# A change to a kernel

A Trainium2 kernel in Tile for eight cores. Each change is traced through the code before it is run; then its result is given, and at the end why.

## The inputs

From the reference program:

~~~python
D_MODEL = 1024
BATCH = 1
SEQ = 1024
DEPTH = 1
CTX_LEN = 256
GRID_W = 64
N_MOD = 9
EPS = 1e-6
D_FF = 2816
ATTN_HEADS = 8
ATTN_KV_HEADS = 2
HEAD_DIM = 64
ROPE_AXIS_DIM = HEAD_DIM // 2
ROPE_THETA = 10000.0
BLOCK_Q = 128
GLA_HEADS = 4
GLA_DK = 64
GLA_DV = 128
GLA_RANK = 16
GLA_GATE_NORM = 16.0
GLA_CHUNK = 64
ATTN_Q_W = ATTN_HEADS * HEAD_DIM
ATTN_KV_W = ATTN_KV_HEADS * HEAD_DIM
GLA_K_W = GLA_HEADS * GLA_DK
GLA_V_W = GLA_HEADS * GLA_DV
N_BRANCH = 2
IN_SIZES = (ATTN_Q_W, ATTN_KV_W, ATTN_KV_W, GLA_K_W, GLA_K_W, GLA_V_W, GLA_V_W, 2 * GLA_RANK, N_BRANCH * D_MODEL)
IN_SPLITS = tuple(int(v) for v in np.cumsum(IN_SIZES)[:-1])
IN_WIDTH = int(sum(IN_SIZES))
kernel_name = "hybrid_gqa_gla_macaron_dit_layer"
_drawn_inputs = setup_float32
def setup_float32(seed: int = 0) -> dict:
    key = jax.random.key(0)
    ks = jax.random.split(key, 19)
    def nrm(k, shape, scale):
        return jax.random.normal(k, shape, jnp.float32) * scale
    D = D_MODEL
    return {
        "x": nrm(ks[0], (BATCH, SEQ, D), 1.0),
        "c": nrm(ks[1], (BATCH, D), 1.0),
        "ctx": nrm(ks[2], (BATCH, CTX_LEN, D), 1.0),
        "c_ctx": nrm(ks[3], (D,), 1.0),
        "w_mod": nrm(ks[4], (DEPTH, D, N_MOD * D), 0.5 * D ** -0.5),
        "b_mod": nrm(ks[5], (DEPTH, N_MOD * D), 0.02),
        "g_norm": 1.0 + nrm(ks[6], (DEPTH, 3, D), 0.02),
        "w_ffn_up": nrm(ks[7], (DEPTH, 2, D, 2 * D_FF), D ** -0.5),
        "w_ffn_down": nrm(ks[8], (DEPTH, 2, D_FF, D), D_FF ** -0.5),
        "w_in": nrm(ks[9], (DEPTH, D, IN_WIDTH), D ** -0.5),
        "g_q": 1.0 + nrm(ks[10], (DEPTH, HEAD_DIM), 0.02),
        "g_k": 1.0 + nrm(ks[11], (DEPTH, HEAD_DIM), 0.02),
        "w_decay": nrm(ks[12], (DEPTH, 2, GLA_RANK, GLA_K_W), GLA_RANK ** -0.5),
        "b_decay": nrm(ks[13], (DEPTH, 2, GLA_K_W), 0.1),
        "g_gla": 1.0 + nrm(ks[14], (DEPTH, GLA_DV), 0.02),
        "w_branch": nrm(ks[15], (DEPTH, N_BRANCH, ATTN_Q_W, D), ATTN_Q_W ** -0.5),
        "b_gate": nrm(ks[16], (DEPTH, N_BRANCH * D), 0.1),
        "w_out": nrm(ks[17], (DEPTH, D, D), D ** -0.5),
        "g_final": 1.0 + nrm(ks[18], (D,), 0.02),
    }
def setup_float32(seed=0):
    import zlib
    import numpy as np
    out = dict(_drawn_inputs(seed))
    spreads = {}
    factors = {'ctx': 5.422,
     'c_ctx': 4.585,
     'b_mod': 3.422,
     'g_norm': 8.0,
     'g_q': 8.0,
     'g_k': 8.0,
     'w_decay': 2.808,
     'b_decay': 8.0,
     'g_gla': 8.0,
     'b_gate': 8.0,
     'g_final': 2.904}
    for name, (base, spread) in spreads.items():
        noise = np.random.default_rng([zlib.crc32(name.encode()), seed]).standard_normal(out[name].shape)
        drawn = base * np.exp(spread * noise) if base else spread * noise
        out[name] = __import__('jax').numpy.asarray(drawn.astype(out[name].dtype))
    for name, factor in factors.items():
        out[name] = (out[name] * factor).astype(out[name].dtype)
    return out
def setup_inputs():
    return {k: jnp.asarray(v).astype(jnp.bfloat16) for k, v in setup_float32(0).items()}
~~~

## The kernel

This version passes the check below. Parts that the changes do not touch are left out, as marked.

~~~python
import contextlib
import itertools
import numpy as np
import ml_dtypes
import concourse.bass as bass
import concourse.tile as tile
from concourse import mybir
from concourse.replica_groups import get_cc_xor_peer_info
AF = mybir.ActivationFunctionType
OP = mybir.AluOpType
F32 = mybir.dt.float32
BF = mybir.dt.bfloat16
U8 = mybir.dt.uint8
AX = mybir.AxisListType
EPS = 1e-6
TOK = ("core_a", "core_b", "hbm")
G8 = [list(range(8))]
def input_shard_spec():
    return {
        "x": (None, ("core_a", "core_b"), None),
        "ctx": (None, ("core_a", "core_b"), None),
        "w_ffn_down": (None, None, "hbm", None),
    }
# ... lines 24 to 45 left out
        same = (i[:, None] // B) == (i[None, :] // B)
# ... lines 47 to 58 left out
def bc(ap, n, axis):
    a = ap.unsqueeze(axis)
    s = list(a.shape)
    s[axis] = n
    return a.to_broadcast(s)
def kernel(tc: tile.TileContext, ins: dict, outs: list) -> None:
    nc = tc.nc
    V, S, P, T = nc.vector, nc.scalar, nc.gpsimd, nc.tensor
# ... lines 67 to 70 left out
    SYNC = mybir.DependencyInfo(mybir.DependencyClass.Sync, mybir.DependencyReason.DATA)
    NOSYNC = mybir.DependencyInfo(mybir.DependencyClass.NoSync, mybir.DependencyReason.DATA)
    def order(first, then):
        tc.add_manual_dep(then.ins, first.ins.name, NOSYNC, reason="engine order")
    def table(name, after):
        t = S.preload_act_table_set(name)
        if after is not None:
            order(after, t)
        return t
    es = contextlib.ExitStack()
    with es:
        cp = es.enter_context(tc.tile_pool(name="const", bufs=1))
        ap0 = es.enter_context(tc.tile_pool(name="acts", bufs=1))
        wp = es.enter_context(tc.tile_pool(name="wts", bufs=8))
        phase = contextlib.ExitStack()
        es.enter_context(phase)
        def pools(tag):
            phase.close()
            return (phase.enter_context(tc.tile_pool(name="pa_" + tag, bufs=1, reuse_waits="tile")),
                    phase.enter_context(tc.tile_pool(name="wk_" + tag, bufs=2, reuse_waits="tile")))
        ap_, wk = pools("a")
        def mm(out, lhsT, rhs, start, stop, **kw):
            return T.matmul(out, lhsT, rhs, start=start, stop=stop, **kw)
        def mmk(out, lhsT, rhs, start, stop):
            return T.matmul(out, lhsT, rhs, start=start, stop=stop, skip_group_check=True)
        cpk = cp.tile([128, 3, 128], BF, name="cpk")
# ... lines 97 to 99 left out
        cr = cp.tile([42, 128], BF, name="cr")
# ... lines 101 to 104 left out
        wmA = ap_.tile([128, 8, 256], BF, name="wmA")
# ... lines 106 to 108 left out
        xs = ap_.tile([128, 2, 1024], BF, name="xs")
        cs = ap_.tile([64, 1024], BF, name="cs")
# ... lines 111 to 114 left out
        pr = cp.tile([33, 128], BF, name="pr")
        chain = []
        holds = []
        def wload(src, hold=None, eng=V):
            t = wp.tile([128, 4096], BF, tag="w")
            a, b = src.shape[1], src.shape[2]
            v = t[:, 0:a * b].rearrange("p (a b) -> p a b", a=a)
            if hold is not None:
                holds.append(eng.tensor_copy(t[0:1, 0:1], hold))
            dma = nc.sync.dma_start(out=v, in_=src)
            if len(chain) >= 2:
                tc.add_manual_dep(dma.ins, chain[-2].ins.name, SYNC, reason="at most two weight loads in flight")
            chain.append(dma)
            return v
        wup = [ins["w_ffn_up"][0, n].rearrange("(kt p) c -> p kt c", p=128) for n in range(2)]
        wdn = [ins["w_ffn_down"][0, n].rearrange("(ft p) d -> p ft d", p=128) for n in range(2)]
        UPS = [[(0, 2), (2, 3), (5, 3), (8, 3)], [(0, 4), (4, 4), (8, 3)]]
        DN = [(0, 4), (4, 4), (8, 3)]
        def upload(n, ci, hold=None, off=(0, 2816), eng=V):
            f0, nf = UPS[n][ci]
            return [wload(wup[n][:, :, bass.ds(half * 1408 + (o + f0 * 128), nf * 128)], hold, eng) for o in off]
        def pair_send(dst, src):
            with tc.collective(replica_groups=G8, alternate_barrier_sems=True, shared_outs=[dst], sems=1) as cc:
                (recv,) = cc.sems
                for arm in tc.SwitchCoreId([mybir.EngineType.Pool], n=128):
                    to = get_cc_xor_peer_info(arm.logical, 1)
                    cc.remote_dma(dst, src, remote_sem=recv, pid=to.peer_pid, routing_id=to.peer_routing_id,
                                  dma_engine_mask=to.peer_dma_mask)
                    cc.wait_inc(recv, bin(get_cc_xor_peer_info(arm.logical ^ 1, 1).peer_dma_mask).count("1"), acquire=[dst])
        ld1 = {0: []}
        for o in (0, 2816):
            t = wp.tile([128, 4096], BF, tag="w")
            ld1[0].append(t[:, 0:2048].rearrange("p (a b) -> p a b", a=8))
        def first(i, k0):
            return nc.sync.dma_start(out=ld1[0][i][:, k0:k0 + 4, :],
                                     in_=wup[0][:, k0:k0 + 4, bass.ds(half * 1408 + i * 2816, 256)])
        first(0, 0)
        onesb = cp.tile([128, 128], BF, name="onesb")
        V.memset(onesb[:], 1.0)
        onesD = cp.tile([128, 128], BF, name="onesD")
        V.memset(onesD[:], 1.0 / 1024)
        epsc = cp.tile([128, 1], F32, name="epsc")
        V.memset(epsc[:], EPS)
        identf = cp.tile([128, 128], F32, name="identf")
        V.tensor_copy(identf[:], identb)
        def rsq(out, x, scale, pre=None):
            a = S.activation(out, x, AF.Ln, scale=scale, bias=epsc[0:x.shape[0], 0:1])
            if pre is not None:
                order(pre, a)
            return S.activation(out, out, AF.Exp, scale=-0.5)
        prc = cp.tile([128, 57], F32, name="prc")
        modA = cp.tile([128, 2, 16], F32, name="modA")
        modB = cp.tile([128, 2, 56], F32, name="modB")
        bA = cp.tile([128, 2], F32, name="bA")
        sc = cp.tile([128, 2, 8], BF, name="sc")
        h0 = ap_.tile([128, 8, 160], BF, name="h0")
        def mcol(i, v):
            return modA[:, v, i * 8:(i + 1) * 8] if i < 2 else modB[:, v, (i - 2) * 8:(i - 1) * 8]
        def modpart(pp, w, nm, bias, out, tag):
            mp = pp.tile([128, nm, 2], F32, tag="st", bufs=2, name="mp" + tag)
# ... lines 175 to 177 left out
            mrow = ap_.tile([128, 2, nm], F32, name="mrow" + tag)
# ... lines 179 to 183 left out
            every = ap_.tile([128, 8, 2 * nm], F32, name="every" + tag)
# ... lines 185 to 188 left out
            def finish():
                V.tensor_copy(out[:].rearrange("p v (r m) -> p r v m", m=nm), every[:].rearrange("p r (v m) -> p r v m", v=2))
            return every, finish
        gs = cp.tile([128, 3, 2, 8], F32, name="gs")
        def mkgs(n):
            for v in range(2):
                V.scalar_tensor_tensor(gs[:, n, v, :], mcol(3 * n + 1, v), 1.0, prc[:, n * 8:(n + 1) * 8], OP.add, OP.mult)
        def modulate(wk, src, rs, n, Tk, out):
            for k in range(8):
                xh = wk.tile([128, Tk], F32, tag="xh", bufs=3)
                V.scalar_tensor_tensor(xh[:, 0:128], src[:, k, 0:128], gs[:, n, 0, k:k + 1], rs[:, 0:128], OP.mult, OP.mult)
                a = S.activation(out[:, k, 0:128], xh[:, 0:128], AF.Identity, bias=mcol(3 * n, 0)[:, k:k + 1])
                if Tk > 128:
                    V.scalar_tensor_tensor(xh[:, 128:Tk], src[:, k, 128:Tk], gs[:, n, 1, k:k + 1], rs[:, 128:Tk], OP.mult, OP.mult)
                    P.tensor_scalar(out[:, k, 128:Tk], xh[:, 128:Tk], mcol(3 * n, 1)[:, k:k + 1], None, OP.add)
            return a
        def glu(wk, pa, pb, act, f, sl):
            t = wk.tile([128, 320], F32, tag="sl", bufs=3, name="sl")
            w = t[:, 0:pa.shape[1]]
            a = S.activation(w, pa, AF.Silu)
            V.tensor_tensor(act[:, f, sl], w, pb, OP.mult)
            return a
        def fill(pp, n, tag, bufs):
            t = pp.tile([128, 512], F32, tag=tag, bufs=bufs, name="fill")
            for _ in range(n):
                mm(t[:], identb, wLw[:, 0:4, :].rearrange("p a b -> p (a b)"), True, True)
        def down(wk, pp, n, Tk, act, snd, rcv, part, own, fin, lag, consts=None, nb=5):
            wd = [wload(wdn[n][:, f0:f0 + nf, :], n3b[0:1, 0, 7, 0:1] if n and f0 == 0 else None) for f0, nf in DN]
            if consts is not None:
                consts()
            for d in range(8):
                pd = pp.tile([128, Tk], F32, tag="u", bufs=nb, name="pd")
                for f in range(11):
                    mm(pd[:], wd[f // 4][:, f % 4, d * 128:(d + 1) * 128], act[:, f, Tk:2 * Tk], f == 0, f == 10)
                part(d, pd[:], snd[:, d, :])
            pair_send(rcv[:], snd[:])
            with tc.manual_schedule(engines={mybir.EngineType.PE}):
                for d in range(8 + lag):
                    if d < 8:
                        acc = pp.tile([128, Tk], F32, tag="u", bufs=nb, name="acc")
                        for f in range(11):
                            mm(acc[:], wd[f // 4][:, f % 4, d * 128:(d + 1) * 128], act[:, f, 0:Tk], f == 0, f == 10)
                        own(d, acc[:])
                    if d >= lag:
                        fin(d - lag, rcv[:, d - lag, :])
        n1 = ap_.tile([128, 8, 320], BF, name="n1")
        act1 = ap_.tile([128, 11, 320], BF, name="act1")
        snd1 = ap_.tile([128, 8, 160], BF, name="snd1")
        rcv1 = ap_.tile([128, 8, 160], BF, name="rcv1")
        h1 = ap0.tile([128, 8, 160], F32, name="h1")
        n2 = ap0.tile([128, 8, 160], BF, name="n2")
        hg = cp.tile([128, 2, 8], F32, name="hg")
        with tc.psum_pool(name="ps1", bufs=1) as pp:
            with tc.manual_schedule(engines={mybir.EngineType.PE, mybir.EngineType.DVE, mybir.EngineType.Activation}):
                table("silu_and_others", None)
                ss = wk.tile([128, 3, 2], F32, tag="ss", bufs=1)
                V.memset(ss[:], 0.5)
                pt = pp.tile([128, 128], BF, tag="st", bufs=2, name="pt")
# ... lines 247 to 251 left out
                warm = pp.tile([128, 384], F32, tag="u", bufs=6, name="warm")
                def heat(n):
                    for _ in range(n):
                        mm(warm[:], identb, cpk[:].rearrange("p a b -> p (a b)"), True, True)
                heat(5)
                evA, finA = modpart(pp, lambda k, m: wmA[:, k, m * 128:(m + 1) * 128], 2, bA[:], modA, "A")
                for c in (1, 2, 3):
                    ld1[c] = upload(0, c, evA[0:1, 0, 0:1], eng=P)
                heat(1)
                xts = []
                for k in range(8):
                    if k % 3 == 0:
                        xts.append(pp.tile([128, 3, 320], BF, tag="u", bufs=6, name="xt"))
                for o in range(2):
                    for k in range(8):
                        T.transpose(xts[k // 3][:, k % 3, o * 128:o * 128 + 128], xs[:, o, k * 128:(k + 1) * 128], identb)
                for k in range(8):
                    T.transpose(xts[k // 3][:, k % 3, 256:320], cs[:, k * 128:(k + 1) * 128], identb[0:64, 0:64])
                heat(3)
                jk = wk.tile([128, 512], BF, tag="jk", bufs=2)
                jk2 = wk.tile([128, 512], BF, tag="jk", bufs=2)
                for j, s_ in enumerate((xs[:, 0, :], xs[:, 1, :], cs[:])):
                    n = s_.shape[0]
                    S.activation(jk[0:n], s_[:, 0:512], AF.Square, accum_out=ss[0:n, j, 0:1])
                    V.scalar_tensor_tensor(jk2[0:n], s_[:, 512:1024], 1.0, s_[:, 512:1024], OP.mult, OP.mult, accum_out=ss[0:n, j, 1:2])
# ... lines 277 to 279 left out
                n1p = ap_.tile([128, 8, 322], BF, name="n1p")
                rs1 = wk.tile([128, 3], F32, tag="rs1", bufs=1)
                def scaledtok(k):
                    xt = xts[k // 3][:, k % 3, :]
                    for v, sl in ((0, slice(0, 256)), (1, slice(256, 320))):
                        if k > 2:
                            V.tensor_scalar(n1p[:, k, sl], xt[:, sl], gs[:, 0, v, k:k + 1], None, OP.mult)
                        else:
                            S.activation(n1p[:, k, sl], xt[:, sl], AF.Copy, scale=gs[:, 0, v, k:k + 1])
# ... lines 289 to 295 left out
                ssh = wk.tile([128, 2, 3], BF, tag="ssh", bufs=1)
                ssf = wk.tile([128, 2, 3], F32, tag="ssf", bufs=1)
# ... lines 298 to 300 left out
                dg1 = wk.tile([128, 3, 2, 128], BF, tag="dg1", bufs=1)
# ... lines 302 to 304 left out
                for j in range(3):
                    nk = min(3, 8 - 3 * j)
                    S.copy(h0[:, 3 * j:3 * j + nk, 0:128], xts[j][:, 0:nk, 0:128])
                    V.tensor_copy(h0[:, 3 * j:3 * j + nk, 128:160], xts[j][:, 0:nk, 256:288])
                w = ld1[0]
                ps0 = [[pp.tile([128, 322], F32, tag="st" if fi * ab else "u", bufs=2 if fi * ab else 6, name="u")
                        for ab in range(2)] for fi in range(2)]
                rsp = pp.tile([128, 320], F32, tag="st", bufs=2, name="rsp")
                for k in (0, 3, 1, 2, 4, 5, 6, 7):
                    for fi in range(2):
                        for ab in range(2):
                            mm(ps0[fi][ab][:], w[ab][:, k, fi * 128:(fi + 1) * 128], n1p[:, k, :], k == 0, k == 7)
                    if k == 4:
                        for b in range(3):
                            n = 128 if b < 2 else 64
                            for i in range(2):
                                mm(rsp[:, b * 128:b * 128 + n], onesb[0:n, :], dg1[0:n, b, i, 0:n], i == 0, i == 1)
                rsb = wk.tile([128, 320], F32, tag="rsb", bufs=1)
                V.tensor_copy(rsb[:], rsp[:])
            def glu0(psa, psb, f):
                ws = wk.tile([128, 2, 2], F32, tag="ws", bufs=2)
                V.tensor_copy(ws[:, 0], psa[:, 320:322])
                V.tensor_copy(ws[:, 1], psb[:, 320:322])
                ta, tb = [wk.tile([128, 320], F32, tag="ta", bufs=4, name="ta") for _ in range(2)]
                V.tensor_tensor(ta[:], psa[:, 0:320], rsb[:], OP.mult)
                V.tensor_tensor(tb[:], psb[:, 0:320], rsb[:], OP.mult)
                av = act1[:, f, :].rearrange("p (o t) -> p o t", o=2)
                for v, (sl, dl) in enumerate(((slice(0, 256), slice(0, 128)), (slice(256, 320), slice(128, 160)))):
                    S.activation(ta[:, sl], ta[:, sl], AF.Silu, bias=ws[:, 0, v:v + 1])
                    a3, b3 = [t[:, sl].rearrange("p (o t) -> p o t", o=2) for t in (ta, tb)]
                    V.scalar_tensor_tensor(av[:, :, dl], b3, ws[:, 1, v:v + 1], a3, OP.add, OP.mult)
            for k in range(8):
                xt = xts[k // 3][:, k % 3, :]
                xh = wk.tile([128, 320], F32, tag="xh1", bufs=4, name="xh")
# ... lines 339 to 344 left out
            def const(arr, dt, name):
                h = nc.inline_tensor(arr, name=name)
                t = cp.tile(list(arr.shape), dt, name=name + "_sb")
                return t, h
# ... lines 349 to 351 left out
            ropet = cp.tile([128, 2, 128], F32, name="ropet")
            smh = nc.inline_tensor(smask, name="smask")
            smt = cp.tile([128, 4, 16], F32, name="smt")
            ggla = cp.tile([128, 128], BF, name="ggla")
            wdec = cp.tile([33, 2, 256], BF, name="wdec")
            order(last, P.memset(wdec[:], 0.0))
            rst = cp.tile([128, 4, 160], F32, name="rst")
# ... lines 359 to 361 left out
            rst2 = cp.tile([128, 4, 16], F32, name="rst2")
            order(last, P.memset(rst2[:], 1.0))
            P.memset(rst2[:, :, 0:1], 0.0)
            kva = ap0.tile([128, 8, 640], BF, name="kva")
            order(last, P.memset(kva[64:128, :, :], 1.0))
            qz = ap0.tile([128, 2, 2, 2, 128], BF, name="qz")
            order(last, P.memset(qz[:], 0.0))
            kc = ap0.tile([128, 2, 256], BF, name="kc")
            order(last, P.memset(kc[64:128, :, :], 1.0))
            vA = ap0.tile([128, 10, 2, 192], BF, name="vA")
            order(last, P.memset(vA[:], 1.0))
            wLw = cp.tile([128, 8, 128], BF, name="wLw")
            ident4 = cp.tile([128, 128, 4], BF, name="ident4")
            order(last, P.tensor_copy(ident4[:], bc(identb, 4, 2)))
            def late(out, in_, after=None):
                order(after or chain[-1], nc.sync.dma_start(out=out, in_=in_))
            def early_consts():
                late(out=pr[0:16, :], in_=ins["b_gate"][0, :].rearrange("(a b) -> a b", b=128))
                for i, g in enumerate(("g_q", "g_k")):
                    for j in range(2):
                        late(out=pr[16 + i:17 + i, j * 64:j * 64 + 64], in_=ins[g][0:1, :])
                late(out=pr[18:26, :], in_=ins["g_final"][:].rearrange("(a b) -> a b", b=128))
                late(out=pr[26:33, :], in_=ins["b_mod"][:, bass.ds(pid * 896 + 2048, 896)].rearrange("o (a b) -> (o a) b", b=128))
            def late_consts():
                late(out=mskt[:], in_=mskh[:])
                late(out=bdt[:], in_=bdh[:])
                late(out=ggla[:], in_=ins["g_gla"][0:1, :].to_broadcast([128, 128]))
                late(out=wdec[0:16, 0, :], in_=ins["w_decay"][0, 0])
                late(out=wdec[16:32, 1, :], in_=ins["w_decay"][0, 1])
                late(out=wdec[32:33, :, :], in_=ins["b_decay"][:, :, :])
                late(out=ropet[:].rearrange("p a b -> p (a b)"),
                                  in_=roph[bass.ds(pid, 1), :, :, :].rearrange("o p a b -> (o p) (a b)"))
                late(out=smt[:].rearrange("p a b -> p (a b)"),
                                  in_=smh[bass.ds(pid, 1), :, :].rearrange("o a b -> o (a b)").to_broadcast([128, 64]))
                late(out=wLw[:], in_=ins["w_in"][0].rearrange("(kt p) c -> p kt c", p=128)[:, :, 2304:2432])
            fin = []
            def between(ci):
                if ci == 0:
                    fin.append([wload(wmv[:, k0:k0 + 4, bass.ds(pid * 896 + 2048, 896)], act1[0:1, 0, 0:1]) for k0 in (0, 4)])
                    early_consts()
                if ci == 1:
                    pt2 = pp.tile([128, 128], BF, tag="st", bufs=2, name="pt2")
                    T.transpose(pt2[:, 0:33], pr[:, :], identb[0:33, 0:33])
                    V.tensor_copy(prc[:, 24:57], pt2[:, 0:33])
                if ci == 2:
                    fin.append(modpart(pp, lambda k, m: fin[0][k // 4][:, k % 4, m * 128:(m + 1) * 128], 7, prc[:, 50:57], modB, "B"))
            last = None
            for ci, (f0, nf) in enumerate(UPS[0]):
                w = ld1[ci] if ci in ld1 else upload(0, ci)
                if ci == 0:
                    for fi in range(2):
                        glu0(ps0[fi][0], ps0[fi][1], fi)
                else:
                    for fi in range(nf):
                        early = f0 + fi == 2
                        src = n1p if early else n1
                        ps = [pp.tile([128, src.shape[2]], F32, tag="u", bufs=6, name="u") for _ in range(2)]
                        for ab in range(2):
                            for k in range(8):
                                mm(ps[ab][:], w[ab][:, k, fi * 128:(fi + 1) * 128], src[:, k, :], k == 0, k == 7)
                        if early:
                            glu0(ps[0], ps[1], 2)
                            continue
                        last = glu(wk, ps[0][:], ps[1][:], act1, f0 + fi, slice(0, 320))
                between(ci)
            fin[1][1]()
            mkgs(1)
            mkgs(2)
            for v in range(2):
                V.tensor_scalar(hg[:, v, :], mcol(2, v), 0.5, None, OP.mult)
            pre = table("natural_log_exp_and_others", last)
        wi = ins["w_in"][0].rearrange("(kt p) c -> p kt c", p=128)
        hgs = ap_.tile([128, 8, 160], F32, name="hgs")
        n2p = ap_.tile([128, 8, 162], BF, name="n2p")
        V.tensor_copy(n2p[:, :, 160], mcol(3, 0))
        V.tensor_copy(n2p[:, :, 161], mcol(3, 1))
        h2 = ap0.tile([128, 8, 128], F32, name="h2")
        h2f = h2[:].rearrange("p a b -> p (a b)")
        kf = h2f[:, 0:160]
        vf = h2f[:, 160:480].rearrange("p (a b) -> p a b", a=2)
        gf = h2f[:, 480:960].rearrange("p (a b) -> p a b", a=3)
        wsh = cp.tile([128, 7, 2], F32, name="wsh")
        low = ap0.tile([33, 160], BF, name="low")
        V.memset(low[32:33, :], 1.0)
        with tc.psum_pool(name="ps1b", bufs=1) as pp:
            st2 = pp.tile([128, 160], F32, tag="st", bufs=1, name="st2")
            sq2 = []
            def scaled(d, out, in_, g):
                if d % 2:
                    S.activation(out, in_, AF.Copy, scale=g)
                else:
                    V.tensor_scalar(out, in_, g, None, OP.mult)
            def part1(d, a, out):
                scaled(d, out[:, 0:128], a[:, 0:128], hg[:, 0, d:d + 1])
                scaled(d, out[:, 128:160], a[:, 128:160], hg[:, 1, d:d + 1])
            def own1(d, a):
                V.scalar_tensor_tensor(h1[:, d, 0:128], a[:, 0:128], hg[:, 0, d:d + 1], h0[:, d, 0:128], OP.mult, OP.add)
                V.scalar_tensor_tensor(h1[:, d, 128:160], a[:, 128:160], hg[:, 1, d:d + 1], h0[:, d, 128:160], OP.mult, OP.add)
            def stat2(d):
                mm(st2[:], onesD[:], sq2[d][:], d == 0, d == 7)
            def fin1(d, r):
                V.tensor_tensor(h1[:, d, :], h1[:, d, :], r, OP.add)
                sq2.append(wk.tile([128, 160], BF, tag="sqd", bufs=5, name="sq"))
                S.activation(sq2[d][:], h1[:, d, :], AF.Square)
                for v, sl in ((0, slice(0, 128)), (1, slice(128, 160))):
                    P.tensor_scalar(hgs[:, d, sl], h1[:, d, sl], gs[:, 1, v, d:d + 1], None, OP.mult)
                S.copy(n2p[:, d, 0:160], hgs[:, d, :])
                if d < 4:
                    stat2(d)
            down(wk, pp, 0, 160, act1, snd1, rcv1, part1, own1, fin1, 4, late_consts, nb=4)
            wA = wload(wi[:, :, 512:1024])
            wB = wload(wi[:, :, 1024:1280])
            pa_ = pp.tile([128, 3, 162], F32, name="pkv")
            pb_ = pp.tile([128, 3, 162], F32, name="pqk")
            pl = pp.tile([128, 162], F32, name="pl")
            with tc.manual_schedule(engines={mybir.EngineType.PE}):
                for k in range(8):
                    for j in range(2):
                        mmk(pa_[:, j, :], wA[:, k, j * 128:(j + 1) * 128], n2p[:, k, :], k == 0 and j == 0, k == 7)
                    mm(pl[:], wLw[:, k, :], n2p[:, k, :], k == 0, k == 7)
                    mmk(pa_[:, 2, :], wB[:, k, 0:128], n2p[:, k, :], False, k == 7)
                    mmk(pb_[:, 0, :], wB[:, k, 128:256], n2p[:, k, :], k == 0, k == 7)
                    for j in range(2):
                        mmk(pb_[:, 1 + j, :], wA[:, k, 256 + j * 128:384 + j * 128], n2p[:, k, :], False, k == 7)
                    for d in {0: (4,), 1: (5, 6), 2: (7,)}.get(k, ()):
                        stat2(d)
            rs2 = ap0.tile([128, 160], F32, name="rs2")
            rsq(rs2[:], st2[:], 1.0, pre)
            for k in range(8):
                xh = wk.tile([128, 160], F32, tag="xh", bufs=3)
# ... lines 492 to 494 left out
            LAT, CTX = slice(0, 128), slice(128, 160)
# ... lines 496 to 501 left out
            lw = wk.tile([32, 160], F32, tag="lw", bufs=1)
# ... lines 503 to 507 left out
        ap_, wk = pools("b")
        kvp = ap_.tile([64, 2, 2, 160], BF, name="kvp")
        stp = ap_.tile([128, 520], F32, name="stp")
        stpb = stp[:, 0:512].bitcast(BF)
        sta = ap_.tile([128, 8, 520], F32, name="sta")
        QK = ap_.tile([128, 2, 2, 160], BF, name="QK")
        gvl = ap_.tile([128, 512], BF, name="gvl")
        gvc = ap_.tile([32, 512], BF, name="gvc")
        qT = ap_.tile([128, 2, 4, 128], BF, name="qT")
        P.memset(qT[64:128], 0.0)
        A = ap_.tile([128, 2, 2, 128], BF, name="A")
        sgg = ap_.tile([128, 512], F32, name="sgg")
        gates = ap_.tile([128, 16, 128], BF, name="gates")
        aT = ap_.tile([128, 4, 128], BF, name="aT")
        glT = ap_.tile([128, 4, 128], BF, name="glT")
        mT = ap_.tile([128, 8, 128], BF, name="mT")
        with tc.psum_pool(name="ps2", bufs=1) as pp, tc.manual_schedule(engines={mybir.EngineType.PE}):
            def tt(shape=(128, 512), dt=F32, name="t", tag="f"):
                return pp.tile(list(shape), dt, tag=tag, bufs=2, name=name)
            def hn_sq(src, n, tag):
                sq = wk.tile([128, n], BF, tag="hsq" + tag, bufs=1)
                S.activation(sq[:], src, AF.Square)
                return sq
            def hn_st(sq, n):
                st = tt((128, n), name="st")
                mm(st[:], blkb, sq[:], True, True)
                return st
            def hn_out(src, st, n, gcol, tag):
                t = wk.tile([128, n], F32, tag="hrs" + tag, bufs=1)
                ex = rsq(t[:], st[:], 1.0 / 64)
                o = wk.tile([128, n], BF, tag=tag, bufs=1)
                V.scalar_tensor_tensor(o[:], src, gcol, t[:], OP.mult, OP.mult)
                return o, ex
            def adv(g, n=None):
                for _ in (itertools.islice(g, n) if n else g):
                    pass
# ... lines 544 to 546 left out
            def wgate(c4, hold=None):
                return wload(wi[:, :, 2336 + c4 * 512:2336 + (c4 + 1) * 512], hold)
# ... lines 549 to 551 left out
            def qmm():
                for p_ in range(4):
                    for k in range(8):
                        mm(pQ[:, p_, :], wQ[:, k, p_ * 128:(p_ + 1) * 128], n2[:, k, 0:128], k == 0, k == 7)
                    yield
            def longmm(out, lhs, w):
                for k in range(8):
                    mm(out, lhs(k), w[:, k, :], k == 0, k == 7)
                    yield
            q_ = qmm()
            adv(q_, 1)
            stk = hn_st(sqk, 160)
            kn, kx = hn_out(kf, stk, 160, prc[:, 41:42], "kn")
            adv(q_, 2)
            prt = tt((128, 128), name="prt")
            mm(prt[:], rotb, kn[:, 0:128], True, True)
            t1 = wk.tile([128, 128], F32, tag="t1", bufs=1)
            V.tensor_tensor(t1[:], kn[:, 0:128], ropet[:, 0, :], OP.mult)
            t2 = wk.tile([128, 128], F32, tag="t2", bufs=1)
            V.tensor_tensor(t2[:], prt[:], ropet[:, 1, :], OP.mult)
            for g in range(2):
                sl = slice(g * 64, g * 64 + 64)
                for v, ts in enumerate((LAT, CTX)):
                    P.tensor_scalar(kvp[:, 1, g, ts], vf[sl, 0, ts], wsh[sl, 1, v:v + 1], None, OP.add)
                S.copy(kvp[:, 0, g, 128:160], kn[sl, 128:160])
                V.tensor_tensor(kvp[:, 0, g, 0:128], t1[sl, :], t2[sl, :], OP.add)
            with tc.collective(replica_groups=G8, alternate_barrier_sems=True, shared_outs=[kva[0:64]], sems=1) as cc:
                (recv,) = cc.sems
                inc = cc.remote_dma_broadcast_einops(kva[0:64], kvp[:].rearrange("p a b c -> p (a b c)"), remote_sem=recv,
                                                     repeat="R p f -> S p R f")
                cc.wait_inc(recv, inc, acquire=[kva[0:64]])
            adv(q_)
            la = ap_.tile([128, 4, 160], F32, name="la")
            mn = ap_.tile([128, 4, 160], F32, name="mn")
            for d in range(2):
                pz = tt((128, 2, 160), name="pz", tag="s2")
                for pr_ in range(2):
                    mm(pz[:, pr_, :], wdec[:, d, pr_ * 128:(pr_ + 1) * 128], low[:], True, True)
                S.activation(la[:, 2 * d:2 * d + 2, :], pz[:], AF.Abs)
                V.tensor_scalar(mn[:, 2 * d:2 * d + 2, :], pz[:], 0.0, None, OP.min)
            pv = tt(name="pv", tag="s1")
            v_ = longmm(pv[:], lambda k: n2[:, k, 0:128], wC)
            pQf = pQ[:].rearrange("p a b -> p (a b)")
# ... lines 595 to 601 left out
            G = ap_.tile([128, 4, 160], F32, name="G")
# ... lines 603 to 615 left out
            q1 = wk.tile([128, 4, 128], F32, tag="q1", bufs=1)
            V.tensor_tensor(q1[:], qn[:].rearrange("p (a b) -> p a b", a=4), bc(ropet[:, 0, :], 4, 1), OP.mult)
            q2 = wk.tile([128, 4, 128], F32, tag="q2", bufs=1)
# ... lines 619 to 627 left out
            for j in range(2):
                P.tensor_scalar(QK[:, 0, j, 0:128], gf[:, 1 + j, 0:128], wsh[:, 4 + j, 0:1], 0.125, OP.add, OP.mult)
            FX = mn
            V.tensor_copy(FX[:, 0:2, :], G[:, 0:2, :])
            V.tensor_tensor(FX[:, 2:4, :], G[:, 2:4, :], la[:, 2:4, :], OP.subtract)
            L = stp[:, 512:520].rearrange("p (a b) -> p a b", a=2)
            V.tensor_copy(L[:, 0, :], G[:, :, 127])
            V.tensor_copy(L[:, 1, :], G[:, :, 159])
            Ls = wk.tile([128, 2, 4], F32, tag="Ls", bufs=1)
            V.tensor_scalar(Ls[:], L, 1.0 / 16, None, OP.mult)
            pg = tt(name="pg", tag="po")
            adv(longmm(pg[:], lambda k: n2[:, k, 0:128], wG))
            hb = cp.tile([128, 16], F32, name="hb")
            V.tensor_scalar(hb[:], prc[:, 24:40], 0.5, None, OP.mult)
            tas = []
            def gate(c4):
                w = wgs[c4]
                for fp in range(2):
                    pgt = tt((128, 2, 128), name="pgt", tag="s2")
                    for fi in range(2):
                        for k in range(8):
                            f = fp * 2 + fi
# ... lines 650 to 658 left out
            E = wk.tile([128, 2, 2, 160], F32, tag="E", bufs=1)
# ... lines 660 to 663 left out
            kS = wk.tile([128, 2, 2, 160], BF, tag="kS", bufs=1)
            for d in (1, 0):
                V.tensor_tensor(kS[:, d], QK[:, 1], E[:, d], OP.mult)
            kN = wk.tile([128, 4, 128], BF, tag="kN", bufs=1)
            kNc = wk.tile([32, 4, 128], BF, tag="kNc", bufs=1)
            def ktrans():
                pT = tt((128, 4, 128), BF, name="pT")
                pTc = tt((32, 4, 128), BF, name="pTc")
                for d in (1, 0):
                    for pr_ in range(2):
                        T.transpose(pT[:, d * 2 + pr_, :], kS[:, d, pr_, 0:128], identb)
                        T.transpose(pTc[:, d * 2 + pr_, :], kS[:, d, pr_, 128:160], identb)
                V.tensor_copy(kN[:], pT[:])
                V.tensor_copy(kNc[:], pTc[:])
            kvv = kva[:].rearrange("p r (a g t) -> p r a g t", a=2, g=2)
            vc = wk.tile([64, 2, 256], BF, tag="vc", bufs=1)
# ... lines 680 to 682 left out
            def vtrans(t5):
                pv_ = tt((128, 5, 2, 64), BF, name="pv", tag="po")
                for tj in range(5):
                    t = t5 * 5 + tj
                    for g in range(2):
                        src = kvv[0:64, t, 1, g, 0:128] if t < 8 else vc[:, g, (t - 8) * 128:(t - 7) * 128]
                        T.transpose(pv_[:, tj, g, :], src, identb[0:64, 0:64])
                S.copy(vA[:, t5 * 5:t5 * 5 + 5, :, 64:128], pv_[:])
            mxc = wk.tile([128, 8, 3], F32, tag="mxc", bufs=1)
            mx = wk.tile([128, 8], F32, tag="mx", bufs=1)
# ... lines 693 to 707 left out
            def pass2(g):
                po = pp.tile([128, 2, 2, 128], F32, tag="po", bufs=2, name="po")
                qg = qT[:, g].rearrange("p a b -> p (a b)")
                pes = {}
                for t in range(11):
                    if t < 10:
# ... lines 714 to 716 left out
                        pes[t] = wk.tile([128, 4, 128], BF, tag="pe", bufs=3, name="pe")
# ... lines 718 to 724 left out
                rcs = [wk.tile([128, 2, 128], F32, tag="rc%d" % e, bufs=1, name="rc") for e in range(2)]
# ... lines 726 to 731 left out
            EQ = wk.tile([128, 2, 2, 128], F32, tag="EQ", bufs=1)
            def level(lv):
                B = 128 >> lv
                h = B // 2
                pa = [tt((128, 2, 128)) for _ in range(2)]
                if B > 1:
                    D = wk.tile([128, 4, 128], F32, tag="D", bufs=4)
# ... lines 739 to 742 left out
                    Ex = wk.tile([128, 4, 128], BF, tag="Ex")
# ... lines 744 to 746 left out
                    LV = wk.tile([128, 4, 128], BF, tag="LV")
                    Lv = LV[:].rearrange("p a (n b) -> p a n b", b=B)
                    Qv = QK[:].rearrange("p a b t -> p (a b) t")[:, :, 0:128].rearrange("p a (n b) -> p a n b", b=B)
                    W = P if lv > 2 else V
# ... lines 751 to 754 left out
                else:
                    q2x = wk.tile([128, 2, 128], BF, tag="q2x", bufs=1)
# ... lines 757 to 769 left out
            def pg_(n):
                for _ in range(n):
                    adv(p0, 1)
                    adv(g123, 1)
# ... lines 774 to 790 left out
            th = wk.tile([128, 512], F32, tag="th", bufs=1)
# ... lines 792 to 827 left out
            Lq = wk.tile([128, 4, 16], F32, tag="Lq", bufs=1)
# ... lines 829 to 831 left out
            Pq = wk.tile([128, 4, 16], F32, tag="Pq", bufs=1)
# ... lines 833 to 836 left out
            cf = wk.tile([128, 4, 16], F32, tag="cf", bufs=1)
            S.activation(cf[:], Lq[:], AF.Exp, scale=1.0 / 16)
            cfb = wk.tile([128, 4, 16], BF, tag="cfb", bufs=1)
# ... lines 840 to 842 left out
            def comb():
                for i in range(4):
                    for s0 in range(0, 16, 4):
                        dg = wk.tile([128, 128, 4], BF, tag="dg", bufs=4)
                        V.tensor_tensor(dg[:], ident4[:], bc(cfb[:, i, s0:s0 + 4], 128, 1), OP.mult)
                        for s_ in range(s0, s0 + 4):
                            sg = (1 if s_ < 8 else 0) if i < 2 else (0 if s_ < 8 else 1)
                            mm(S0p[:, i, :], dg[:, :, s_ - s0], stv[:, s_ % 8, sg, i, :], s_ == 0, s_ == 15)
                        yield
# ... lines 852 to 869 left out
            S0 = wk.tile([128, 4, 128], BF, tag="S0", bufs=1)
# ... lines 871 to 878 left out
            gss = wk.tile([128, 4], F32, tag="gss", bufs=1)
            gjk = wk.tile([128, 4, 128], BF, tag="gjk", bufs=1)
# ... lines 881 to 883 left out
            gn = wk.tile([128, 4, 128], BF, tag="gn", bufs=1)
# ... lines 885 to 887 left out
            def ya(k, *hfs):
                for hf in hfs or range(2):
                    for dd in range(4):
                        d = hf * 4 + dd
                        mmk(pya[hf][:, dd, :], wbr[0][:, k, d * 128:(d + 1) * 128], aT[:, k, :], k == 0 and dd == 0, k == 3)
            def ygla():
# ... lines 894 to 898 left out
                for hf in range(2):
# ... lines 900 to 904 left out
                    m = wk.tile([128, 4, 128], BF, tag="m", bufs=4, name="m1")
# ... lines 906 to 923 left out
            for hf in range(2):
                m = wk.tile([128, 4, 128], BF, tag="m", bufs=4, name="m0")
                V.scalar_tensor_tensor(m[:], gates[:, hf * 4:hf * 4 + 4, :], 1.0, pya[hf][:], OP.add, OP.mult)
                V.tensor_tensor(mT[:, hf * 4:hf * 4 + 4, :], m1s[hf][:], m[:], OP.add)
            hm = cp.tile([128, 8], F32, name="hm")
            V.tensor_scalar(hm[:], mcol(5, 0), 0.5, None, OP.mult)
            st3 = pp.tile([128, 128], F32, tag="s1", bufs=2, name="st3")
            pws = []
            sqs = []
            def stat(d):
                mm(st3[:], onesD[:], sqs[d][:], d == 0, d == 7)
            def pwmm(d, ks):
                if len(pws) == d:
                    pws.append(tt((128, 128), name="pw", tag=("po", "s2", "f")[d % 3]))
                for k in ks:
                    mm(pws[d][:], wo[k // 4][:, k % 4, d * 128:(d + 1) * 128], mT[:, k, :], k == 0, k == 7)
            for d in range(3):
                pwmm(d, range(4))
            for d in range(8):
                pwmm(d, range(4 if d < 3 else 0, 8))
                V.scalar_tensor_tensor(h2[:, d, :], pws[d][:], hm[:, d:d + 1], h1[:, d, 0:128], OP.mult, OP.add)
                sq = wk.tile([128, 128], BF, tag="sqd", bufs=4)
# ... lines 946 to 954 left out
            rs3 = cp.tile([128, 128], F32, name="rs3")
            rsq(rs3[:], st3[:], 1.0)
        ap_, wk = pools("c")
        act2 = ap_.tile([128, 11, 256], BF, name="act2")
        n3b = ap_.tile([128, 2, 8, 128], BF, name="n3b")
        n3 = n3b[:, 0]
        snd2 = ap_.tile([128, 8, 128], BF, name="snd2")
        rcv2 = ap_.tile([128, 8, 128], BF, name="rcv2")
        oa = ap_.tile([128, 2, 8, 512], BF, name="oa")
        hg2 = cp.tile([128, 8], F32, name="hg2")
        V.tensor_scalar(hg2[:], mcol(8, 0), 0.5, None, OP.mult)
        with tc.psum_pool(name="ps5", bufs=1) as pp:
# ... lines 967 to 969 left out
            def part2(d, a, out):
                scaled(d, out, a, hg2[:, d:d + 1])
            h3p = ap_.tile([128, 8, 128], F32, name="h3p")
            def own2(d, a):
                V.scalar_tensor_tensor(h3p[:, d, :], a, hg2[:, d:d + 1], h2[:, d, :], OP.mult, OP.add)
            def tail2(d):
                ssp, pso = fin2
                sq, hT = hts[d]
                mm(ssp[:], sq[:], onesb[:, 0:1], d == 0, d == 7)
                T.transpose(pso[d // 4][:, (d % 4) * 128:(d % 4 + 1) * 128], hT[:], identf[:])
            hts = []
            def fin2_(d, r):
                if d == 0:
                    fin2.append(pp.tile([128, 1], F32, name="ssp"))
                    fin2.append([pp.tile([128, 512], F32, name="pso%d" % i) for i in range(2)])
                h3 = wk.tile([128, 128], F32, tag="h3", bufs=3)
                V.tensor_tensor(h3[:], h3p[:, d, :], r, OP.add)
                sq = wk.tile([128, 128], BF, tag="sq", bufs=3)
# ... lines 988 to 993 left out
                hT = wk.tile([128, 128], F32, tag="hT", bufs=3)
# ... lines 995 to 1001 left out
            for ci, (f0, nf) in enumerate(UPS[1]):
                w = upload(1, ci)
                for o, sl in ((0, slice(0, 128)), (1, slice(128, 256))) if ci == 0 else ((None, slice(0, 256)),):
                    for fi in range(nf):
                        ps = pp.tile([128, 2, sl.stop - sl.start], F32, tag="u", bufs=5, name="u")
# ... lines 1007 to 1013 left out
            rf = wk.tile([128, 1], F32, tag="rf", bufs=1)
            ssp, pso = fin2
            rsq(rf[:], ssp[:], 1.0 / 1024, pre)
            ob = ap_.tile([128, 1024], BF, name="ob")
# ... lines 1018 to 1038 left out
~~~

## The check

Each version is built for the chip and then run in the instruction-level simulator with its race detector on. The run must end, and the outputs must be finite and agree with the reference within bounds. A version can fail by a data race, a semaphore race, a deadlock, NaN or inf, wrong values, a read of memory that it has not written, or a refusal by the build. The simulator fills memory that was never written with NaN and refuses most reads of bytes that still belong to an earlier tile. Tile gives a tile its slot at its first write; tiles of one tag take their slots in the order in which the code first writes them, while other ready work may be reordered; a deadlock over slots is found when the kernel is built. The race detector takes semaphore waits and drains, with what follows from them, as order. Queue order serves between TensorE's matmuls and transposes, except in the row-tile case below; on another engine it does not order a compute instruction's write after an earlier compute instruction's read, whatever the distance. It also counts as data races, when nothing orders them, two engines on one PSUM bank and 32-partition quadrant, reads included; two matmuls from different row tiles of one tiling mode into one bank and quadrant; and two Pool instructions in which different Q7 cores both read or both write the same 16 partitions, the cores being counted from each operand's start partition. A wait on an engine's compute instruction covers its earlier compute instructions. Most reads of SBUF or PSUM bytes last written under another tensor's name are refused, padding included.

## Change 1, to the kernel above

~~~diff
--- before.py
+++ after.py
@@ -249,7 +249,7 @@
                 V.tensor_copy(bA[:], pt[:, 16:18])
                 V.tensor_copy(prc[:, 0:24], pt[:, 18:42])
                 table("natural_log_exp_and_others", None)
-                warm = pp.tile([128, 384], F32, tag="u", bufs=6, name="warm")
+                warm = pp.tile([128, 384], F32, tag="pa", name="warm")
                 def heat(n):
                     for _ in range(n):
                         mm(warm[:], identb, cpk[:].rearrange("p a b -> p (a b)"), True, True)
@@ -261,7 +261,7 @@
                 xts = []
                 for k in range(8):
                     if k % 3 == 0:
-                        xts.append(pp.tile([128, 3, 320], BF, tag="u", bufs=6, name="xt"))
+                        xts.append(pp.tile([128, 3, 320], BF, tag=("pa", "pb", "u")[k // 3], bufs=(1, 1, 4)[k // 3], name="xt"))
                 for o in range(2):
                     for k in range(8):
                         T.transpose(xts[k // 3][:, k % 3, o * 128:o * 128 + 128], xs[:, o, k * 128:(k + 1) * 128], identb)
@@ -307,7 +307,7 @@
                     S.copy(h0[:, 3 * j:3 * j + nk, 0:128], xts[j][:, 0:nk, 0:128])
                     V.tensor_copy(h0[:, 3 * j:3 * j + nk, 128:160], xts[j][:, 0:nk, 256:288])
                 w = ld1[0]
-                ps0 = [[pp.tile([128, 322], F32, tag="st" if fi * ab else "u", bufs=2 if fi * ab else 6, name="u")
+                ps0 = [[pp.tile([128, 322], F32, tag="st" if fi * ab else "u", bufs=2 if fi * ab else 4, name="u")
                         for ab in range(2)] for fi in range(2)]
                 rsp = pp.tile([128, 320], F32, tag="st", bufs=2, name="rsp")
                 for k in (0, 3, 1, 2, 4, 5, 6, 7):
@@ -415,7 +415,7 @@
                     for fi in range(nf):
                         early = f0 + fi == 2
                         src = n1p if early else n1
-                        ps = [pp.tile([128, src.shape[2]], F32, tag="u", bufs=6, name="u") for _ in range(2)]
+                        ps = [pp.tile([128, src.shape[2]], F32, tag="u", bufs=4, name="u") for _ in range(2)]
                         for ab in range(2):
                             for k in range(8):
                                 mm(ps[ab][:], w[ab][:, k, fi * 128:(fi + 1) * 128], src[:, k, :], k == 0, k == 7)
@@ -430,21 +430,20 @@
             for v in range(2):
                 V.tensor_scalar(hg[:, v, :], mcol(2, v), 0.5, None, OP.mult)
             pre = table("natural_log_exp_and_others", last)
-        wi = ins["w_in"][0].rearrange("(kt p) c -> p kt c", p=128)
-        hgs = ap_.tile([128, 8, 160], F32, name="hgs")
-        n2p = ap_.tile([128, 8, 162], BF, name="n2p")
-        V.tensor_copy(n2p[:, :, 160], mcol(3, 0))
-        V.tensor_copy(n2p[:, :, 161], mcol(3, 1))
-        h2 = ap0.tile([128, 8, 128], F32, name="h2")
-        h2f = h2[:].rearrange("p a b -> p (a b)")
-        kf = h2f[:, 0:160]
-        vf = h2f[:, 160:480].rearrange("p (a b) -> p a b", a=2)
-        gf = h2f[:, 480:960].rearrange("p (a b) -> p a b", a=3)
-        wsh = cp.tile([128, 7, 2], F32, name="wsh")
-        low = ap0.tile([33, 160], BF, name="low")
-        V.memset(low[32:33, :], 1.0)
-        with tc.psum_pool(name="ps1b", bufs=1) as pp:
-            st2 = pp.tile([128, 160], F32, tag="st", bufs=1, name="st2")
+            wi = ins["w_in"][0].rearrange("(kt p) c -> p kt c", p=128)
+            hgs = ap_.tile([128, 8, 160], F32, name="hgs")
+            n2p = ap_.tile([128, 8, 162], BF, name="n2p")
+            V.tensor_copy(n2p[:, :, 160], mcol(3, 0))
+            V.tensor_copy(n2p[:, :, 161], mcol(3, 1))
+            h2 = ap0.tile([128, 8, 128], F32, name="h2")
+            h2f = h2[:].rearrange("p a b -> p (a b)")
+            kf = h2f[:, 0:160]
+            vf = h2f[:, 160:480].rearrange("p (a b) -> p a b", a=2)
+            gf = h2f[:, 480:960].rearrange("p (a b) -> p a b", a=3)
+            wsh = cp.tile([128, 7, 2], F32, name="wsh")
+            low = ap0.tile([33, 160], BF, name="low")
+            V.memset(low[32:33, :], 1.0)
+            st2 = pp.tile([128, 160], F32, tag="st", bufs=2, name="st2")
             sq2 = []
             def scaled(d, out, in_, g):
                 if d % 2:
@@ -464,16 +463,19 @@
                 sq2.append(wk.tile([128, 160], BF, tag="sqd", bufs=5, name="sq"))
                 S.activation(sq2[d][:], h1[:, d, :], AF.Square)
                 for v, sl in ((0, slice(0, 128)), (1, slice(128, 160))):
-                    P.tensor_scalar(hgs[:, d, sl], h1[:, d, sl], gs[:, 1, v, d:d + 1], None, OP.mult)
-                S.copy(n2p[:, d, 0:160], hgs[:, d, :])
+                    V.tensor_scalar(n2p[:, d, sl], h1[:, d, sl], gs[:, 1, v, d:d + 1], None, OP.mult)
+                    if d % 2:
+                        S.activation(hgs[:, d, sl], h1[:, d, sl], AF.Copy, scale=gs[:, 1, v, d:d + 1])
+                    else:
+                        P.tensor_scalar(hgs[:, d, sl], h1[:, d, sl], gs[:, 1, v, d:d + 1], None, OP.mult)
                 if d < 4:
                     stat2(d)
             down(wk, pp, 0, 160, act1, snd1, rcv1, part1, own1, fin1, 4, late_consts, nb=4)
             wA = wload(wi[:, :, 512:1024])
             wB = wload(wi[:, :, 1024:1280])
-            pa_ = pp.tile([128, 3, 162], F32, name="pkv")
-            pb_ = pp.tile([128, 3, 162], F32, name="pqk")
-            pl = pp.tile([128, 162], F32, name="pl")
+            pa_ = pp.tile([128, 3, 162], F32, tag="pa", name="pkv")
+            pb_ = pp.tile([128, 3, 162], F32, tag="pb", name="pqk")
+            pl = pp.tile([128, 162], F32, tag="st", bufs=2, name="pl")
             with tc.manual_schedule(engines={mybir.EngineType.PE}):
                 for k in range(8):
                     for j in range(2):
@@ -514,7 +516,6 @@
         gvl = ap_.tile([128, 512], BF, name="gvl")
         gvc = ap_.tile([32, 512], BF, name="gvc")
         qT = ap_.tile([128, 2, 4, 128], BF, name="qT")
-        P.memset(qT[64:128], 0.0)
         A = ap_.tile([128, 2, 2, 128], BF, name="A")
         sgg = ap_.tile([128, 512], F32, name="sgg")
         gates = ap_.tile([128, 16, 128], BF, name="gates")
@@ -528,8 +529,10 @@
                 sq = wk.tile([128, n], BF, tag="hsq" + tag, bufs=1)
                 S.activation(sq[:], src, AF.Square)
                 return sq
-            def hn_st(sq, n):
-                st = tt((128, n), name="st")
+            stk0 = tt((128, 160), name="st")
+            pg = tt(name="pg", tag="po")
+            def hn_st(sq, n, st=None):
+                st = st or tt((128, n), name="st")
                 mm(st[:], blkb, sq[:], True, True)
                 return st
             def hn_out(src, st, n, gcol, tag):
@@ -560,7 +563,7 @@
                     yield
             q_ = qmm()
             adv(q_, 1)
-            stk = hn_st(sqk, 160)
+            stk = hn_st(sqk, 160, stk0)
             kn, kx = hn_out(kf, stk, 160, prc[:, 41:42], "kn")
             adv(q_, 2)
             prt = tt((128, 128), name="prt")
@@ -572,7 +575,7 @@
             for g in range(2):
                 sl = slice(g * 64, g * 64 + 64)
                 for v, ts in enumerate((LAT, CTX)):
-                    P.tensor_scalar(kvp[:, 1, g, ts], vf[sl, 0, ts], wsh[sl, 1, v:v + 1], None, OP.add)
+                    S.activation(kvp[:, 1, g, ts], vf[sl, 0, ts], AF.Identity, bias=wsh[sl, 1, v:v + 1])
                 S.copy(kvp[:, 0, g, 128:160], kn[sl, 128:160])
                 V.tensor_tensor(kvp[:, 0, g, 0:128], t1[sl, :], t2[sl, :], OP.add)
             with tc.collective(replica_groups=G8, alternate_barrier_sems=True, shared_outs=[kva[0:64]], sems=1) as cc:
@@ -581,6 +584,7 @@
                                                      repeat="R p f -> S p R f")
                 cc.wait_inc(recv, inc, acquire=[kva[0:64]])
             adv(q_)
+            P.memset(qT[64:128], 0.0)
             la = ap_.tile([128, 4, 160], F32, name="la")
             mn = ap_.tile([128, 4, 160], F32, name="mn")
             for d in range(2):
@@ -635,7 +639,6 @@
             V.tensor_copy(L[:, 1, :], G[:, :, 159])
             Ls = wk.tile([128, 2, 4], F32, tag="Ls", bufs=1)
             V.tensor_scalar(Ls[:], L, 1.0 / 16, None, OP.mult)
-            pg = tt(name="pg", tag="po")
             adv(longmm(pg[:], lambda k: n2[:, k, 0:128], wG))
             hb = cp.tile([128, 16], F32, name="hb")
             V.tensor_scalar(hb[:], prc[:, 24:40], 0.5, None, OP.mult)
~~~

### Trace

1. The diff, hunk by hunk.
 - Hunk 1: `warm` (1536 B, one PSUM bank) goes from tag `u` to tag `pa`, with the pool default `bufs=1`.
 - Hunk 2: `xts[0]`, `xts[1]`, `xts[2]` go from `u` to `pa` (1 slot), `pb` (1) and `u` (4).
 - Hunks 3 and 4: the three `u` tiles of `ps0` and the up-projection `ps` pairs use `u` with 4 slots instead of 6.
 - Hunk 5: pool `ps1b` goes; its code moves inside `ps1`; `st2` takes tag `st` with 2 slots.
 - Hunk 6: `fin1` writes `n2p` on VectorE directly, and `hgs` on ScalarE (odd d) or Pool (even d). `pa_`, `pb_`, `pl` take tags `pa`, `pb`, `st`.
 - Hunks 7 and 11: `P.memset(qT[64:128], 0.0)` moves after `adv(q_)`.
 - Hunks 8, 9, 12: `stk0` and `pg` get their `tile()` call early; `hn_st` takes an optional tile.
 - Hunk 10: the value half of `kvp` is written by ScalarE instead of Pool.

2. Bank count of `ps1`. Tags: `st` 2, `pa` 1, `pb` 1, `u` 4, which is 8 slots. The widest tiles are `xt` at 3·320·2 = 1920 B and `pkv` and `pqk` at 3·162·4 = 1944 B, all under 2048 B. The Trainium skill's PSUM page gives 8 banks of 2 KiB per partition, so the pool fills PSUM exactly. The old pool had 2 + 6 = 8. This closes.

3. Lifetime of `warm` in tag `pa`. The order in the text is:
 - `warm = pp.tile([128, 384], F32, tag="pa", name="warm")`
 - `heat(5)`: five matmuls into `warm[:]`. The first write takes the only `pa` slot.
 - `evA, finA = modpart(...)`, partly left out; its printed PSUM tile uses `st`.
 - `heat(1)`: one more matmul into `warm[:]`.
 - the `xts` list, then `T.transpose(xts[k // 3][:, k % 3, o * 128:o * 128 + 128], ...)`, 16 of them, then 8 for the context.
 - `heat(3)`: three more matmuls into `warm[:]`.
 Question: may `xts[0]` take the slot before `heat(3)` has run? The release of a tile depends on all of its accessors. `warm` has 5 + 1 + 3 = 9 writers on TensorE, and the last three follow the transposes.

4. Trips by hand. At o = 0, k = 0 the transpose targets `xts[0][:, 0, 0:128]`. It is the first write of `xts[0]`, tag `pa`, one slot, held by `warm`, so it needs the release of `warm`. That release needs matmuls 7 to 9, those of `heat(3)`. At a middle trip, o = 0, k = 4, the target is `xts[1]` in tag `pb`, which is free, but it stands behind k = 0 on TensorE. At the last trip, the context transpose k = 7, the target is `xts[2]` in `u`, also free. After it comes `heat(3)`.

5. Question: could the scheduler move `heat(3)` ahead of the transposes? The whole stretch lies under `with tc.manual_schedule(engines={mybir.EngineType.PE, mybir.EngineType.DVE, mybir.EngineType.Activation})`. TensorE is in that set, so its instructions keep the written order. The transpose at o = 0, k = 0 must issue before `heat(3)`, and it waits for a slot that only `heat(3)` can free. The cycle is: transpose into `xts[0]` → release of `warm` → `heat(3)` → transpose into `xts[0]`.

6. Question: does `heat(3)` write some other tile? `heat` is `mm(warm[:], identb, ...)`, a closure over the name `warm`. The text from the assignment to `heat(3)` is all printed, and nothing rebinds `warm` there; `modpart` has its own locals. In the version before, `warm` took one of six `u` slots and the `xts` three more, so all four lived together and `heat(3)` was harmless. Finding: one slot is asked of two tiles whose uses interleave on one engine in fixed order, a deadlock over slots.

7. The rest of `u` with 4 slots. `xts[2]` holds one, and `ps0` takes three, since only `fi * ab` = 1 uses `st`: 1 + 3 = 4. The early f = 2 pair then needs two slots, freed by `glu0` for f = 0 and 1, which read their tiles earlier in the text. The reads of `xts` in the `xh` loop come before `glu0`. No second cycle shows here. The later pairs take 2 of 4, and `down` passes `nb=4`, which agrees.

8. Tag `st`. `pt`, `mpA`, `ps0[1][1]`, `rsp`, `pt2`, `mpB`, `st2` and `pl` pass through two slots. `st2` stays live until `rsq(rs2[:], st2[:], 1.0, pre)`. `pl` is first written at the k = 0 trip of the projection, while `st2` is open; together they use both slots, and `mpB` is read by then. `pa_` and `pb_` would follow `xts[0]` and `xts[1]`, whose last printed use is the `xh` loop. The groups with `skip_group_check` keep one tile each and their start flags, so closing `ps1b` changes no zero region.

9. `fin1`. `V.tensor_scalar(n2p[:, d, sl], h1[:, d, sl], gs[:, 1, v, d:d + 1], None, OP.mult)` reads and writes SBUF with a `[P, 1]` scalar, which VectorE allows. Columns 0 to 159 come from the two slices, and 160 and 161 from the two `V.tensor_copy` lines kept above. `hgs` is wholly written for every d: ScalarE at d = 1, Pool at d = 0 and 4, ScalarE at d = 7. The readers of `hgs` lie in left-out lines; the bytes and name stay the same. The Pool case has no PSUM operand.

10. `kvp`. For g = 1, `S.activation(kvp[:, 1, g, ts], vf[sl, 0, ts], AF.Identity, bias=wsh[sl, 1, v:v + 1])` reads partitions 64 to 127 and writes 0 to 63. The neighbour `S.copy(kvp[:, 0, g, 128:160], kn[sl, 128:160])` has that very shift on ScalarE. A per-partition bias is an operand ScalarE takes, and scaling by 1 with that bias gives the old sum. The slices 0:128 and 128:160 fill the value half.

11. `qT` and the early tiles. The memset of `qT[64:128]` now comes after the broadcast, still before any printed reader, `pass2`; lines that fill the lower half are left out. `stk0` and `pg` receive slots at first write: `stk0` in `hn_st(sqk, 160, stk0)` and `pg` in the `longmm` that kept its place. Moving only the `tile()` calls therefore alters no slot order.

12. Weighing. Steps 7 to 11 produce no fault. Steps 3 to 6 give a cycle on every schedule: `warm` cannot be released before `heat(3)`, and the first `xts[0]` transpose stands in front of it in TensorE's fixed order. Such a cycle over slots would be found when the kernel is built, before any value is computed. The forecast is a deadlock over the `pa` slot.

Verdict before the run: it deadlocks (chance of passing: 6 in 100).

### Result

The version deadlocked.

~~~text
concourse.bass_interp.DeadlockException: Deadlock detected!
Tile xt_221 (needed by I-224, InstMatmult from kernel.py::267) is waiting for a slot of tag 'pa' of pool 'ps1' (bufs=1); all of that tag's slots are held by warm_166.
If the tiles on a line above must be live at the same time, raise bufs= for their tag or give some of them another tag.
Core 0, ins I-225, InstMatmult from kernel.py::267 deadlocked waiting for instruction I-224, InstMatmult from kernel.py::267 to start in instruction I-225
Core 0, ins I-226, InstMatmult from kernel.py::267 deadlocked waiting for instruction I-225, InstMatmult from kernel.py::267 to start in instruction I-226
Core 0, ins I-232, InstMatmult from kernel.py::267 deadlocked waiting for instruction I-226, InstMatmult from kernels/tile_own_d
~~~

## Trying a fix

Steps 3 to 6 found this fault: xt_221, needed by I-224, is `xts[0]`, and warm_166, holding the one 'pa' slot, is `warm`. `warm` needs a slot outside `pa` and `pb`; `u` suits, since its filler ends before `ps0`. The message is cut at I-232.

~~~diff
--- before.py
+++ after.py
@@ -250,5 +250,5 @@
                 V.tensor_copy(prc[:, 0:24], pt[:, 18:42])
                 table("natural_log_exp_and_others", None)
-                warm = pp.tile([128, 384], F32, tag="pa", name="warm")
+                warm = pp.tile([128, 384], F32, tag="u", bufs=4, name="warm")
                 def heat(n):
                     for _ in range(n):
~~~

The first `xts[0]` transpose finds `pa` free. In `u`, `warm`, `xts[2]` and two `ps0` tiles fill four slots; the third `ps0` tile waits for `warm`, whose printed writes all come earlier. The pool stays at eight banks. The wait matches the old one, where seven tiles shared six slots. What remains is a second fault behind the deadlock: `st2` and `pl` sharing `st`, or the moved writes of `kvp` and `qT`. None shows in the printed lines. Chance of passing: 87 in 100.

The patched version passed the check.

The run confirms that moving `warm` removes the deadlock; the patched version was not run on a chip. The patch cures the fault for the check. It gives up one part of the change, `warm` in `pa`, and keeps the other hunks. The third `ps0` tile again waits for `warm`, behind writes that TensorE's order already puts first. No other printed place needs mending, and no run tested the hunks one by one.

## Why change 1 failed

The rule that decides is that a tile gives its slot back only after all its accessors. It comes from how Tile releases tiles, together with the code's `bufs=1` and PE in the set of `tc.manual_schedule`, which keeps the written order on TensorE. Before the change, six `u` slots held `warm` and all three `xts` at once, so no transpose had to wait for `heat(3)`.

On a chip. The build stops while the instructions are being ordered, so no program exists and nothing reaches a chip.

The trace in hindsight. The forecast was right, by the right cause, and step 5 decided it. Steps 3 and 4 recount correctly: 5 + 1 + 3 = 9 matmuls into `warm`, and 16 + 8 transposes. Step 2's 2 + 1 + 1 + 4 = 8 banks holds. Step 7's 1 + 3 = 4 `u` slots holds for the failing version; in the patched version `warm` is a fifth tile there, and its printed writes all come before the first write of the third `ps0` tile.

Steps 3, 9 and 11 touch left-out lines of `modpart`, the readers of `hgs` and the lower half of `qT`. The patched version keeps every hunk but the `warm` line, so its pass shows that steps 7 to 11 hid no fault that the check finds with the hunks together.

To carry over. When a PSUM tile moves to a tag with fewer slots, list every later use of the tile, helper closures such as `heat` included, and check that none has to come after the first write of the tile that needs its slot, whether through a dependency or, as here, through an engine order fixed by `tc.manual_schedule`.
